# A change to a kernel

A Trainium2 kernel in raw Bass. Each change is traced through the code before it is run; then its result is given, and at the end why.

## The inputs

From the reference program:

~~~python
D_MODEL = 1024
BATCH = 1
SEQ = 256
DEPTH = 1
DEC_BATCH = 8
DEC_SEQ = 1
PAST_LEN = 1024
PAGE_SIZE = 128
CONV_WIDTH = D_MODEL // 4
CONV_K = 3
ATTN_HEAD_DIM = 64
ATTN_HEADS = (D_MODEL - CONV_WIDTH) // ATTN_HEAD_DIM
ATTN_WIDTH = ATTN_HEADS * ATTN_HEAD_DIM
D_MIX = CONV_WIDTH + ATTN_WIDTH
D_IN_PROJ = 3 * CONV_WIDTH + 3 * ATTN_WIDTH
DILATED_PATTERNS = ((128, 1), (512, 4), (2048, 16))
WINDOW_MAX = max(w for w, _ in DILATED_PATTERNS)
ATTN_SCALE = 1.0 / math.sqrt(ATTN_HEAD_DIM)
N_BUCKETS = 32
MAX_DISTANCE = WINDOW_MAX
MEM_TOKENS = 256
MEM_HEADS = 4
MEM_HEAD_DIM = D_MODEL // MEM_HEADS
MEM_WIDTH = MEM_HEADS * MEM_HEAD_DIM
MEM_SCALE = 1.0 / math.sqrt(MEM_HEAD_DIM)
N_EXPERTS = 32
TOP_K = 4
D_FF = D_MODEL
SWIGLU_LIMIT = 7.0
SWIGLU_ALPHA = 1.702
EXPERT_BLOCK = 128
LN_EPS = 1e-5
DEEPNORM_ALPHA = (2 * DEPTH) ** 0.25
DEEPNORM_BETA = (8 * DEPTH) ** -0.25
NEG_INF = -1e30
kernel_name = 'hymba_conv_dilated_attn_moe_decoder_step'
~~~

The reference program's inputs, by name, type and shape:

~~~text
x_prompt: float32 [1, 256, 1024]
x_sample: float32 [8, 1, 1024]
mem_prompt: float32 [1, 256, 1024]
cache_win_k: float32 [1, 8, 1024, 12, 64]
cache_win_v: float32 [1, 8, 1024, 12, 64]
state_conv: float32 [1, 8, 2, 256]
cache_mem_k: float32 [1, 8, 256, 4, 256]
cache_mem_v: float32 [1, 8, 256, 4, 256]
rel_bias_table: float32 [32, 12]
w_in: float32 [1, 1024, 3072]
w_conv: float32 [1, 3, 256]
w_out: float32 [1, 1024, 1024]
ln1_g: float32 [1, 1024]
ln1_b: float32 [1, 1024]
w_mem_q: float32 [1, 1024, 1024]
w_mem_k: float32 [1, 1024, 1024]
w_mem_v: float32 [1, 1024, 1024]
w_mem_o: float32 [1, 1024, 1024]
ln2_g: float32 [1, 1024]
ln2_b: float32 [1, 1024]
w_router: float32 [1, 1024, 32]
b_router: float32 [1, 32]
w_gate_up: float32 [1, 32, 1024, 2048]
b_gate_up: float32 [1, 32, 2048]
w_down: float32 [1, 32, 1024, 1024]
b_down: float32 [1, 32, 1024]
ln3_g: float32 [1, 1024]
ln3_b: float32 [1, 1024]
~~~

## The kernel

This version passes the check below. Parts that the changes do not touch are left out, as marked.

~~~python
import math
from contextlib import ExitStack
import numpy as np
import concourse.bass as bass
from concourse import mybir
F32 = mybir.dt.float32
BF16 = mybir.dt.bfloat16
F32R = mybir.dt.float32r
I32 = mybir.dt.int32
ALU = mybir.AluOpType
ACT = mybir.ActivationFunctionType
AX = mybir.AxisListType
P = 128
D = 1024
DC = D // P
NP_ = 256
NS = 8
T = NP_ + NS
TCH = [(0, P), (P, P), (2 * P, NS)]
CW = 256
H = 12
E = 64
AW = H * E
HP = H // 2
NPROJ = 3 * CW + 3 * AW
MH = 4
MT = 256
NX = 32
TOPK = 4
SLOTS = 64
EPS = 1e-5
ALPHA = 2 ** 0.25
PAST = 1024
PATTERNS = ((128, 1), (512, 4), (2048, 16))
# ... lines 35 to 41 stand in the diff
XSTART = 5
# ... lines 43 to 49 stand in the diff
    return sum(1 for w, s in PATTERNS if 0 <= d <= w and d % s == 0)
def bucket(d):
    half = 16
    if d < half:
# ... lines 54 to 84 left out
def stream():
    s = [("xp", 0)] + [("win", i) for i in range(4)] + [("mp", 0)] + [("win", i) for i in range(4, 12)]
    rows = lambda i: [("qb", i), ("wk", 2 * i), ("wk", 2 * i + 1)]
    s += rows(0) + [("wmv", 0)] + rows(1) + [("wmv", i) for i in range(1, 4)] + rows(2)
    s += [("wmk", i) for i in range(2)] + rows(3) + [("wmk", i) for i in range(2, 4)]
    s += [("wv", b) for b in range(NS)]
# ... lines 91 to 97 stand in the diff
NPRE = len(STREAM)
NATB = (4, 4, 6, 0, 2, 4, 6, 4)
KEYS_AT = (1, 2, 4, 5, 6, 7, 8, 10)
# ... lines 101 to 104 left out
def decoder_layer(nc, x_prompt, x_sample, mem_prompt, cache_win_k, cache_win_v, state_conv, cache_mem_k,
# ... lines 106 to 109 left out
    with ctx:
        def sem(name):
            return ctx.enter_context(nc.semaphore(name))
# ... lines 113 to 119 left out
        arena = ctx.enter_context(nc.sbuf_tensor("arena", [P, ARENA], F32))
# ... lines 121 to 125 left out
        ps = ctx.enter_context(nc.psum_tensor("ps", [P, 8, 512], F32))
        psf = ps[:, :, :].rearrange("p b n -> p (b n)")
# ... lines 128 to 149 left out
        ident = con("ident")
# ... lines 151 to 153 left out
        def tiny(n):
            a = cut[0]
            cut[0] += n
            assert cut[0] <= 700
            return small[:, a:a + n]
        a_xT = region(DC * T)
        xT = view(a_xT, DC, T)
        a_xh = region(3 * D)
        xh = view(a_xh, 3, D)
# ... lines 163 to 173 left out
        mixT = view(a_mix, DC, T)
        a_memT = region(DC * MT)
        memT = view(a_memT, DC, MT)
        memkT = view(a_memT, DC, MT)
        memk_nat = view(a_xh, 2, D)
# ... lines 179 to 208 left out
        gcol, bcol = ([par[:, 6 + DC * (2 * i + j):6 + DC * (2 * i + j) + DC] for i in range(2)] for j in range(2))
# ... lines 210 to 213 left out
        mv = tiny(6).rearrange("p (t n) -> p t n", t=3)
        rstd = tiny(6).rearrange("p (t n) -> p t n", t=3)
        tab = tiny(H)
        tab8 = tiny(NS * H)
        bsm = tiny(2 * H).rearrange("p (c h) -> p c h", c=2)
        brc = tiny(1)
        bself = tiny(1)
        warm = tiny(2)
# ... lines 222 to 227 stand in the diff
        one3 = tiny(NX)
        m0 = a_proj
        xTe = view(m0, DC, P)
# ... lines 231 to 283 left out
        s_half = sem("s_half")
        s_dn = sem("s_dn")
        s_dn_out = sem("s_dn_out")
# ... lines 287 to 291 left out
        s_nat_out = sem("s_nat_out")
        s_nat_act = sem("s_nat_act")
# ... lines 294 to 299 stand in the diff
        s_mr = sem("s_mr")
        s_alpha = sem("s_alpha")
# ... lines 302 to 312 left out
        s_av = sem("s_av")
        s_av_out = sem("s_av_out")
        s_kq = sem("s_kq")
        s_kr = sem("s_kr")
        s_mkT = sem("s_mkT")
        s_mkT_out = sem("s_mkT_out")
# ... lines 319 to 328 left out
        s_sat_out = sem("s_sat_out")
        s_selfw = sem("s_selfw")
        s_selfd = sem("s_selfd")
        s_ln = sem("s_ln")
        s_var = sem("s_var")
        s_sq = sem("s_sq")
        s_xh = sem("s_xh")
        s_lt = sem("s_lt")
        s_lt_out = sem("s_lt_out")
# ... lines 338 to 381 left out
        def arrived(eng, key):
            n = AT[key]
            if key[0] in ("qb", "mqb"):
                if key[0] == "qb":
                    eng.wait_ge(s_spread[key[1]], 16)
                else:
                    eng.wait_ge(s_mq[key[1]], 16)
                return
            eng.wait_ge(landed[n % RING], landed_at(n))
        def slot(key):
            return ring[:, AT[key] % RING, :]
        def quarters(key):
            return slot(key).rearrange("p (k n) -> p k n", k=4)
# ... lines 395 to 399 left out
        def reader_done(eng, n):
            what, i = STREAM[n]
            if what == "xp":
                eng.wait_ge(s_xT, DC)
            elif what == "mp":
# ... lines 405 to 410 stand in the diff
                else:
                    per = 2 if what in ("wmv", "wmk") else 4
                    eng.wait_ge(s_dn, TILE0[what] + per * (i // 2 + 1))
            elif what == "qb":
                eng.wait_ge(s_kq, 2 * i + 2)
            elif what == "wk":
                eng.wait_ge(s_kr, i + 1)
            elif what == "mqb":
                eng.wait_ge(s_kr2, KEYS_IN_TURN.index(2 * i + 1) + 1)
            elif what == "mk":
                eng.wait_ge(s_kr2, KEYS_IN_TURN.index(i) + 1)
            else:
                eng.wait_ge(s_sav, i // 4 + 1 + (2 if what == "mv" else 0))
# ... lines 424 to 433 left out
        def item_arrived(eng, r, m):
            base = 0 if m % ESLOTS < 4 else LBASE[(NPRE + m % ESLOTS - 4) % RING]
            eng.wait_ge(expert_landed(m), 48 * r + (16 * (m // ESLOTS) + 16 + base))
# ... lines 437 to 452 left out
        def _(sp):
# ... lines 454 to 463 left out
            for n, (what, i) in enumerate(STREAM):
# ... lines 465 to 472 left out
                elif what in GROUP0:
                    w = {"win": w_in, "wmk": w_mem_k, "wmv": w_mem_v, "wout": w_out, "wmq": w_mem_q,
                         "wmo": w_mem_o}[what][0]
                    r0, c0 = 512 * (i % 2), 512 * (i // 2)
# ... lines 477 to 553 left out
        def _(pool):
# ... lines 555 to 587 left out
            pool.dma_start(scratch_q, qs_nat[0:NS, 0:AW]).then_inc(s_qscr, 16)
            pool.wait_ge(s_qscr, 16)
# ... lines 590 to 609 left out
            pool.wait_ge(s_dn_out, 32)
            pool.dma_start(mrows(o_mv), memv).then_inc(s_mst, 16)
            pool.dma_start(mrows(o_mk), memk_nat).then_inc(s_mst, 16)
            pool.wait_ge(s_nat_out, 5)
            pool.dma_start(scratch_mq, qs_nat[0:NS, :]).then_inc(s_qscr, 16)
            pool.wait_ge(s_qscr, 32)
            for i in MEM_PAIRS:
                spread("mqb", scratch_mq, D, i, s_mq[i])
            pool.wait_ge(s_kvst, 96)
            pool.dma_start(wr, w_router[0].rearrange("(c p) e -> p c e", p=P)).then_inc(s_late, 16)
            pool.wait_ge(s_dn, 56)
            pool.dma_start(g3[:, 0, :], ln3_g.broadcast_to((P, D))).then_inc(s_g3, 16)
            pool.dma_start(g3[:, 1, :], ln3_b.broadcast_to((P, D))).then_inc(s_g3, 16)
            pool.wait_ge(s_yz, 1)
            pool.dma_start(yb[0:NX], b_down[0].rearrange("e (h n) -> e h n", h=2)).then_inc(s_first, 16)
            for t in range(2):
                pool.wait_ge(s_x2b, t + 1)
# ... lines 627 to 633 stand in the diff
        @block.scalar
        def _(act):
            def x_high(c):
                act.wait_ge(s_xT, c + 1)
                nc.scalar.copy(x_hi[c], ps[:, XBANK[c], 0:T]).then_inc(s_xhi, 1)
            def dense_out(n, dst, width, scale=1.0):
                act.wait_ge(s_dn, n + 1)
                nc.scalar.activation(dst, ps[:, n % 4, 0:width], ACT.Copy, scale=scale).then_inc(s_dn_out, 1)
# ... lines 642 to 653 left out
            def bias_part(i):
                n, half = (2 * NX, NX, 3 * NX)[i // 2], i % 2
# ... lines 656 to 684 left out
            def av_out(h):
                act.wait_ge(s_av, h + 1)
                r = E * (h % 2)
                nc.scalar.copy(mixT[r:r + E, 2 + h // 2, 0:NP_], ps[r:r + E, 7, 0:NP_]).then_inc(s_av_out, 1)
# ... lines 689 to 702 left out
            def sample_exp(k, n, own_score):
# ... lines 704 to 706 left out
                if own_score:
                    nc.scalar.activation(es[0:n, 256:257], ssm[0:n, 0:1], ACT.Exp,
                                         bias=ssm[0:n, 2:3]).then_inc(s_sex, 1)
            def sample_av_out(k, width):
                for g in range(2):
                    act.wait_ge(s_sav, 2 * k + g + 1)
# ... lines 713 to 735 stand in the diff
            sample_exp(0, NS * H, True)
            sample_av_out(0, AW)
            nc.scalar.activation(warm[:, 0:1], con("ones")[:, 0:1], ACT.Sqrt)
# ... lines 739 to 742 left out
            nc.scalar.copy(xh[:, 0, :], psf[:, 3072:4096]).then_inc(s_mqs_out, 1)
            for n in range(40, 48):
                dense_out(n, mqT[:, n - 40, 0:NP_], NP_, 1.0 / 16)
            for h in range(H, H + MH + 2):
# ... lines 747 to 750 left out
                if h >= H + 2:
                    act.wait_ge(s_av, h - 1)
                    j = h - 2 - H
                    nc.scalar.copy(mixT[:, 2 * j:2 * j + 2, 0:NP_],
                                   ps[:, 7, :].rearrange("p (c n) -> p c n", c=2)).then_inc(s_av_out, 1)
# ... lines 756 to 797 left out
        def _(dve):
            own = [0]
            def link(ins):
                own[0] += 1
                ins.then_inc(dve_own, 1)
                dve.wait_ge(dve_own, own[0])
# ... lines 804 to 833 left out
            def rows_out(k, dst, n, width):
                b = NATB[k]
                dve.wait_ge(s_nat, k + 1)
                nc.vector.tensor_copy(dst, psf[0:n, 512 * b:512 * b + width]).then_inc(s_nat_out, 1)
            def bias_rest(n, half, i):
                dve.wait_ge(s_bcut, i)
                cols = slice(D * half, D * half + D)
                nc.vector.tensor_tensor(bgu_f[0:n, cols], bgu_f[0:n, cols], bgu3[0:n, cols],
                                        ALU.subtract).then_inc(s_brest, 1)
# ... lines 843 to 848 left out
            for c in range(DC):
                dve.wait_ge(s_mT, c + 1)
                nc.vector.tensor_copy(memT[:, c, :], ps[:, 4 + c % 4, 0:MT]).then_inc(s_mT_out, 1)
# ... lines 852 to 855 left out
            low_parts(11, 12)
            link(nc.vector.tensor_tensor(one3[0:3 * NX, :], ident[0:3 * NX, 0:NX], ident[0:3 * NX, NX:2 * NX],
# ... lines 858 to 863 stand in the diff
            u = proj[:, GC0:GC0 + 2, :]
            link(nc.vector.tensor_tensor(u, u, proj[:, HH0:HH0 + 2, :], ALU.mult))
            low_parts(12, 13)
            nc.vector.tensor_copy(ur[:, :, 0:NS], u[:, :, NP_:T]).then_inc(s_conv, 1)
            nc.vector.tensor_copy(ur[:, :, NS:NS + 2], u[:, :, NP_ - 2:NP_]).then_inc(s_conv, 1)
# ... lines 869 to 884 left out
            def key_sums(kk, width, heads, b, n_products, done):
# ... lines 886 to 889 left out
                nc.vector.tensor_reduce(dst, src, AX.X, ALU.add).then_inc(done, 1)
# ... lines 891 to 901 left out
            nc.vector.tensor_copy(beforeb, con("before")).then_inc(s_low, 1)
# ... lines 903 to 910 left out
            def head_max(h):
# ... lines 912 to 917 left out
                for c, (a, z, w) in enumerate(((0, 128, 128), (128, 384, 0))):
                    nc.vector.tensor_tensor_reduce(lg[:, b, a:z], ps[:, 4 + b, a:z], bias_of(h)[:, w:256], 1.0, -3e38,
                                                   ALU.add, ALU.max, mx[:, b, c:c + 1]).then_inc(dve_own, 1)
                    own[0] += 1
                dve.wait_ge(dve_own, own[0])
                nc.vector.tensor_scalar(nm[:, b, :], mx[:, b, :], -1.0, None, ALU.mult).then_inc(s_nm, 1)
# ... lines 924 to 930 left out
            def key_scores(b):
                arrived(dve, ("mqb", b // 2))
                arrived(dve, ("mk", b))
                for c in range(2):
                    for h in range(MH):
                        k = halves(("mk", b))[:, c, MT * h:MT * h + MT]
                        q = slot(("mqb", b // 2))[:, (b % 2) * D + MT * h:(b % 2) * D + MT * h + MT]
                        to = (c * NS + b) * MH + h
                        ins = nc.vector.tensor_tensor_reduce(k, k, q, 1.0, 0.0, ALU.mult, ALU.add,
                                                             ssc[:, to:to + 1])
                ins.then_inc(s_kr2, 1)
            for step in range(H):
# ... lines 943 to 945 left out
                if step in KEYS_AT:
                    b = KEYS_AT.index(step)
# ... lines 948 to 956 stand in the diff
                    dve.wait_ge(s_selfw, 32)
                    link(nc.vector.tensor_tensor(sself[0:n, :], sself[0:n, :], bself[0:n, :], ALU.add))
                dve.wait_ge(s_sT, k + 1)
                link(nc.vector.tensor_reduce(ssm[0:n, 1:2], ps[0:n, 4, 0:256], AX.X, ALU.max))
                if k == 0:
                    link(nc.vector.tensor_copy(ssm[0:n, 0:1], sself[0:n, :]))
                    link(nc.vector.tensor_tensor(ssm[0:n, 1:2], ssm[0:n, 1:2], ssm[0:n, 0:1], ALU.max))
                nc.vector.tensor_scalar(ssm[0:n, 2:3], ssm[0:n, 1:2], -1.0, None, ALU.mult).then_inc(s_snm, 1)
                dve.wait_ge(s_sex, 2 if k == 0 else 3)
                if k == 0:
                    link(nc.vector.tensor_tensor(ssm[0:n, 3:4], ssm[0:n, 3:4], es[0:n, 256:257], ALU.add))
# ... lines 968 to 973 stand in the diff
                dve.wait_ge(s_spT, k + 1)
                if k == 0:
                    nc.vector.tensor_tensor(selfw[0:NS, 0:n], ps[0:NS, 6, 0:n], con("own")[0:NS, :],
                                            ALU.mult).then_inc(s_spT_out, 1)
                nc.vector.tensor_copy(pts[:, :, 0:n], ps[:, 5, 0:2 * n].rearrange("p (c n) -> p c n", c=2)).then_inc(
                    s_spT_out, 1)
            def sample_pick(k):
                for g in range(2):
                    dve.wait_ge(s_sat, 2 * k + g + 1)
                    base = 2048 + 1024 * g
                    c0 = NP_ + 4 * g
                    for c in range(HP if k == 0 else DC):
                        lanes = psf[:, base + P * c:base + P * c + P].rearrange("p (l h) -> p h l", l=4)
                        if k == 0:
                            for i in range(2):
                                r = E * i
                                nc.vector.tensor_copy(mixT[r:r + E, 2 + c, c0:c0 + 4],
# ... lines 991 to 1005 stand in the diff
                    if j == 0:
                        between()
                dve.wait_ge(dve_own, own[0])
                link(nc.vector.bn_aggr(mv[0:n, t, :], stats[0:n, t, :]))
# ... lines 1010 to 1016 stand in the diff
                                                   ALU.mult, ALU.mult).then_inc(s_mr, 1)
# ... lines 1018 to 1029 stand in the diff
                    n = TCH[t][1]
                    stats_of(2, i, t, LASTB[t])
                    if i:
                        nc.vector.scalar_tensor_tensor(
                            yo[0:n, t, :], psf[0:n, 512 * LASTB[t]:512 * LASTB[t] + D], mv[0:n, t, 0:1],
                            g3[0:n, 0, :], ALU.subtract, ALU.mult).then_inc(s_g3d, 1)
                    scale_of(2, i, t, i == 0)
                    if i:
# ... lines 1038 to 1054 stand in the diff
                s_nat_out, 1)
            for b in KEYS_IN_TURN[:KEYS_FIRST]:
                key_scores(b)
            def mem_head_max(h):
# ... lines 1059 to 1063 left out
                nc.vector.tensor_scalar(nm[:, b, :], mx[:, b, :], -1.0, None, ALU.mult).then_inc(s_nm, 1)
            mem_parts = ((0, 256), (256, 512))
            mem_head_max(H)
            for h in range(H, H + MH):
# ... lines 1068 to 1078 stand in the diff
                ins = nc.vector.memset(tl, 0.0)
                if tl is not yb:
                    own[0] += 1
# ... lines 1082 to 1085 left out
            nc.vector.tensor_scalar(lgTs[0:NX, :], ps[0:NX, 0, 0:T], brc[0:NX, :], None, ALU.add).then_inc(
# ... lines 1087 to 1103 left out
            for t in range(3):
                own[0] += 1
                nc.vector.tensor_tensor_scan(cum[:, t, :], con("ones")[:, 0:NX], eqm[:, t, :], left[:, t:t + 1],
                                             ALU.mult, ALU.add).then_inc(dve_own, 1)
# ... lines 1108 to 1212 left out
        def _(pe):
            mm = nc.tensor.matmul
            tp = nc.tensor.transpose
# ... lines 1216 to 1222 left out
            for c in range(DC):
# ... lines 1224 to 1229 left out
                tp(ps[:, b, NP_:T], xh[0:NS, 2, cols], ident[0:NS, 0:NS]).then_inc(s_xT, 1)
            def turn_memory():
# ... lines 1232 to 1234 left out
                for c in range(DC):
# ... lines 1236 to 1238 left out
                    tp(ps[:, 4 + c % 4, P:2 * P], m2_[:, 1, P * c:P * c + P], ident).then_inc(s_mT, 1)
            def small_turns():
# ... lines 1241 to 1249 left out
                for c in range(2):
                    tp(ps[:, 6, 16 * c:16 * c + 16], xh[0:2 * NS, 0, P * c:P * c + P], ident[0:2 * NS, 0:2 * NS])
                pe.wait_ge(s_par, 16 * 6)
                n_par = 6 + 4 * DC
                tp(ps[:, 6, 32:32 + n_par], par_rows[0:n_par, :], ident[0:n_par, 0:n_par]).then_inc(s_bt, 1)
# ... lines 1255 to 1261 stand in the diff
                n0 = TILE0[what] + count * (i // 2)
                for j in range(count):
                    n = n0 + j
                    if i % 2 == 0 and n >= 4:
                        pe.wait_ge(s_dn_out, n - 3)
                    out, lhs, rhs = tiles[j]
                    for k in range(4):
                        kk = 4 * (i % 2) + k
# ... lines 1270 to 1277 stand in the diff
                         lambda w, k, kk: x[:, kk, 0:width]) for j in range(4)]
            def token_rows(x):
# ... lines 1280 to 1282 left out
            def win_half(i):
                for p in (2 * i, 2 * i + 1):
                    pe.wait_ge(s_wlo, p + 1)
                    for j in range(4):
                        n = 4 * (i // 2) + j
                        if p % 4 == 0 and n >= 4:
                            pe.wait_ge(s_dn_out, n - 3)
# ... lines 1290 to 1296 left out
                        if p % 4 == 3:
                            ins.then_inc(s_dn, 1)
# ... lines 1299 to 1331 left out
            def scores(h):
# ... lines 1333 to 1338 left out
                mm(ps[:, b, P:3 * P], q[:, P:2 * P], k[:, 0:2 * P], start=True, stop=True).then_inc(s_sc, 1)
# ... lines 1340 to 1346 left out
            def values(h):
                pe.wait_ge(s_pt_out, h + 1)
                if h >= 1:
                    pe.wait_ge(s_av_out, h)
# ... lines 1351 to 1358 left out
            for step in range(H + 2):
# ... lines 1360 to 1363 left out
                if step >= 2:
                    values(step - 2)
# ... lines 1366 to 1393 stand in the diff
                if k == 0:
# ... lines 1395 to 1400 stand in the diff
                    for a in range(0, width, 512):
                        z = min(a + 512, width)
                        for t in terms:
                            for lane in range(4):
                                b = 4 * g + lane
                                if a == 0 and t == 0:
                                    arrived(pe, (vv, b))
                                out = psf[32 * lane:32 * lane + 32, 2048 + 1024 * g + a:2048 + 1024 * g + z]
                                if t < 2:
                                    w = pts[:, t, heads * b:heads * b + 32]
                                    v = halves((vv, b))[:, t, a:z]
                                else:
                                    w = selfw[0:NS, heads * b:heads * b + 32]
# ... lines 1414 to 1451 stand in the diff
                    arrived(pe, ("wmq", i))
                    w = quarters(("wmq", i))
                    for k in range(4):
                        ins = mm(ps[32 * k:32 * k + 32, 6 + i // 2, :], xT[:, 4 * (i % 2) + k, SROWS:SROWS + 32],
                                 w[:, k, :], start=(i % 2 == 0), stop=(i % 2 == 1), skip_group_check=True)
                ins.then_inc(s_mqs, 1)
            def sum_sample_queries():
                pe.wait_ge(s_mqs_out, 1)
                pe.wait_ge(s_pick, 1)
# ... lines 1461 to 1469 left out
            pe.wait_ge(s_dn_out, 48)
            for h in range(H, H + MH + 2):
# ... lines 1472 to 1482 left out
                if 1 <= j <= MH:
                    pe.wait_ge(s_pn, 2 * h)
                    pe.wait_ge(s_pt_out, h - 1)
                    for qc in range(2):
                        for mc in range(2):
                            ins = tp(ps[:, 6, MT * mc + P * qc:MT * mc + P * qc + P],
                                     lg[:, (h - 1) % 2, MT * qc + P * mc:MT * qc + P * mc + P], ident)
                    ins.then_inc(s_pt, 1)
                if j >= 2:
                    pe.wait_ge(s_pt_out, h - 1)
                    pe.wait_ge(s_av_out, h - 2)
                    for ec in range(2):
                        c0 = MT * (j - 2) + P * ec
                        for mc in range(2):
# ... lines 1497 to 1506 stand in the diff
                ins = mm(ps[0:NX, 0, 0:T], wr[:, c, :], xT[:, c, :], start=(c == 0), stop=(c == 7))
            ins.then_inc(s_rt, 1)
            def x2_rows(t):
                (t0, n), b = TCH[t], (4, 6, 2)[t]
# ... lines 1511 to 1551 left out
            def gate_up(r, k, it):
                a = k % 2
                for c in range(-1, 8):
# ... lines 1555 to 1560 left out
                    for gu in range(2):
                        for j in range(2):
                            ins = mm(ps[64 * j:64 * j + 64, 6 * a + gu, :], x,
                                     w[:, D * gu + 512 * j:D * gu + 512 * j + 512], start=(c < 0), stop=(c == 7),
                                     skip_group_check=True)
# ... lines 1566 to 1582 left out
            def down(r, k):
                for i in range(4):
                    item_arrived(pe, r, ITEM_AT[k, 8 + i])
                    w = expert_slot(ITEM_AT[k, 8 + i]).rearrange("p (k n) -> p k n", k=2)
                    for kk in range(2):
                        m = 2 * i + kk
                        x = actT[:, m % 4, 64 * (m // 4):64 * (m // 4) + 64]
                        for j in range(2):
                            half = j if k % 2 == 0 else 1 - j
# ... lines 1592 to 1594 left out
            def scatter(it, c):
                half = c // 4
# ... lines 1597 to 1617 left out
            def sum_turned(t, half):
                t0, n = TCH[t]
                for c in range(4 * half, 4 * half + 4):
                    a = 512 * LASTB[t] + P * c
                    mm(psf[0:n, a:a + P], xT[:, c, t0:t0 + n], ident, start=(c % 4 == 0), stop=False,
                       skip_group_check=True)
# ... lines 1624 to 1653 left out
            for t in LORDER:
                t0, n = TCH[t]
# ... lines 1656 to 1683 left out
~~~

## The check

Each version is built for the chip and then run in the instruction-level simulator with its race detector on. The run must end, and the outputs must be finite and agree with the reference within bounds. A version can fail by a data race, a semaphore race, a deadlock, NaN or inf, wrong values, a read of memory that it has not written, or a refusal by the build. The simulator fills memory that was never written with NaN and refuses most reads of bytes that still belong to an earlier tile.

## Change 1, to the kernel above

~~~diff
--- before.py
+++ after.py
@@ -35,7 +35,7 @@
 NEG = -1e30
 RING = 12
 SHIFTS = 16
-ROWB = (4, 6, 0)
+ROWB = (4, 0)
 LASTB = (6, 2, 0)
 LORDER = (1, 0, 2)
 XBANK = (4, 5, 6, 7, 0, 1, 2, 3)
@@ -43,7 +43,7 @@
 BIAS_PARTS = (3, 5, 7, 9, 11, 13)
 MEM_PAIRS = (2, 0, 3, 1)
 KEYS_IN_TURN = (4, 5, 0, 1, 6, 7, 2, 3)
-KEYS_FIRST = 5
+KEYS_FIRST = 2
 SROWS = NP_ + NS - 32
 GB0, GC0, HH0, Q0, K0, V0 = 0, 2, 4, 6, 12, 18
 def reach(d):
@@ -91,7 +91,7 @@
     s += [("wout", i) for i in range(4)] + [("wmq", i) for i in range(4)]
     for i in MEM_PAIRS:
         s += [("mqb", i), ("mk", 2 * i), ("mk", 2 * i + 1)]
-    s += [("mv", b) for b in range(NS)] + [("wmo", i) for i in range(4)]
+    s += [("mv", b) for b in range(4)] + [("wmo", i) for i in range(4)] + [("mv", b) for b in range(4, NS)]
     return s
 STREAM = stream()
 AT = {key: n for n, key in enumerate(STREAM)}
@@ -222,6 +222,11 @@
         sself = tiny(1)
         dself = tiny(H)
         pick_s = tiny(NS)
+        mean_w = tiny(P)
+        squares_s = tab8[:, 0:DC * NS].rearrange("p (c n) -> p c n", c=DC)
+        sums_s = tab8[:, DC * NS:(DC + 2) * NS].rearrange("p (k n) -> p k n", k=2)
+        part_s = xh[:, 2, :]
+        x_s = xT[:, :, NP_:T]
         a_low = a_small + cut[0]
         tiny(P)
         beforeb, onesb = (arena[:, a_low + 64 * i:a_low + 64 * i + 64].bitcast(BF16) for i in range(2))
@@ -294,6 +299,17 @@
         s_qscr = sem("s_qscr")
         s_mq = [sem(f"s_mq{i}") for i in range(4)]
         s_kr2 = sem("s_kr2")
+        s_sd = sem("s_sd")
+        s_part = sem("s_part")
+        s_pk = sem("s_pk")
+        s_sx = sem("s_sx")
+        s_sm = sem("s_sm")
+        s_sx2 = sem("s_sx2")
+        s_sv = sem("s_sv")
+        s_sve = sem("s_sve")
+        s_svq = sem("s_svq")
+        s_xs = sem("s_xs")
+        s_mw = sem("s_mw")
         s_mqs = sem("s_mqs")
         s_mqs_out = sem("s_mqs_out")
         s_pick = sem("s_pick")
@@ -405,6 +421,8 @@
                 eng.wait_ge(s_mT, DC)
             elif what == "win":
                 piece_used(eng, 2 * i + 1)
+            elif what in ("wout", "wmo"):
+                eng.wait_ge(s_sd, 1 if what == "wout" else 2)
             elif what in GROUP0:
                 if i % 2 == 0:
                     eng.wait_ge(s_half, GROUP0[what] + i // 2 + 1 - GROUP0["wmv"])
@@ -627,7 +645,7 @@
                 nc.gpsimd.tensor_tensor(x3[:, t, 2, :], rest[:, t, :], x3[:, t, 1, :], ALU.subtract).then_inc(s_x3, 1)
             y1 = yo[:, LORDER[0], :]
             pool.wait_ge(s_g3, 32)
-            pool.wait_ge(s_xh, 7)
+            pool.wait_ge(s_xh, 5)
             nc.gpsimd.tensor_tensor(y1, y1, g3[:, 0, :], ALU.mult).then_inc(s_y1, 1)
             pool.wait_ge(s_y1, 1)
             nc.gpsimd.tensor_tensor(y1, y1, g3[:, 1, :], ALU.add).then_inc(s_y1, 1)
@@ -713,23 +731,26 @@
                     nc.scalar.copy(avs[:, g, 0:width], psf[:, 2048 + 1024 * g:2048 + 1024 * g + width]).then_inc(
                         s_sav_out, 1)
             def layer_norm(k):
-                for t, (_, n) in enumerate(TCH):
-                    act.wait_ge(s_var, 3 * k + t + 1)
-                    nc.scalar.activation(rstd[0:n, t, 0:1], rstd[0:n, t, 0:1], ACT.Sqrt).then_inc(s_sq, 1)
-                    act.wait_ge(s_mr, 3 * k + t + 1)
-                    nc.scalar.activation(xh[0:n, t, :], psf[0:n, 512 * ROWB[t]:512 * ROWB[t] + D], ACT.Identity,
-                                         bias=mv[0:n, t, 1:2], scale=rstd[0:n, t, 1:2]).then_inc(s_xh, 1)
+                for t in range(2):
+                    act.wait_ge(s_var, 2 * k + t + 1)
+                    nc.scalar.activation(rstd[:, t, 0:1], rstd[:, t, 0:1], ACT.Sqrt).then_inc(s_sq, 1)
+                    act.wait_ge(s_mr, 2 * k + t + 1)
+                    nc.scalar.activation(xh[:, t, :], psf[:, 512 * ROWB[t]:512 * ROWB[t] + D], ACT.Identity,
+                                         bias=mv[:, t, 1:2], scale=rstd[:, t, 1:2]).then_inc(s_xh, 1)
                 for c in range(0, DC, 2):
+                    if c == 6:
+                        act.wait_ge(s_sve, k + 1)
+                        nc.scalar.activation(sums_s[:, 0, :], sums_s[:, 0, :], ACT.Sqrt).then_inc(s_svq, 1)
                     act.wait_ge(s_lt, DC * k + c + 1)
-                    nc.scalar.activation(xT[:, c, :], ps[:, 2 + c % 4, 0:T], ACT.Identity, bias=bcol[k][:, c:c + 1],
-                                         scale=gcol[k][:, c:c + 1]).then_inc(s_lt_out, 1)
+                    nc.scalar.activation(xT[:, c, 0:NP_], ps[:, 2 + c % 4, 0:NP_], ACT.Identity,
+                                         bias=bcol[k][:, c:c + 1], scale=gcol[k][:, c:c + 1]).then_inc(s_lt_out, 1)
             def last_layer_norm():
                 for i, t in enumerate(LORDER):
                     n = TCH[t][1]
-                    act.wait_ge(s_var, 6 + i + 1)
+                    act.wait_ge(s_var, 4 + i + 1)
                     nc.scalar.activation(rstd[0:n, t, 0:1], rstd[0:n, t, 0:1], ACT.Sqrt).then_inc(s_sq, 1)
                     if i == 0:
-                        act.wait_ge(s_mr, 6 + 1)
+                        act.wait_ge(s_mr, 4 + 1)
                         nc.scalar.activation(yo[0:n, t, :], psf[0:n, 512 * LASTB[t]:512 * LASTB[t] + D],
                                              ACT.Identity, bias=mv[0:n, t, 1:2], scale=rstd[0:n, t, 1:2]).then_inc(
                                                  s_xh, 1)
@@ -858,6 +879,10 @@
                                          ALU.add))
             link(nc.vector.tensor_tensor(one3[0:3 * NX, :], one3[0:3 * NX, :], ident[0:3 * NX, 2 * NX:3 * NX],
                                          ALU.add))
+            nc.vector.memset(mean_w, 1.0 / D).then_inc(s_mw, 1)
+            link(nc.vector.tensor_tensor(pick_s, ident[:, 24:32], ident[:, 56:64], ALU.add))
+            link(nc.vector.tensor_tensor(pick_s, pick_s, ident[:, 88:96], ALU.add))
+            nc.vector.tensor_tensor(pick_s, pick_s, ident[:, 120:128], ALU.add).then_inc(s_pick, 1)
             dve.wait_ge(s_dn_out, 6)
             dve.wait_ge(s_par, 16 * 6)
             dve.wait_ge(s_bt_out, 5)
@@ -948,9 +973,6 @@
                     key_products(b)
                     key_sums("wk", AW, H, b, b + 1, s_kr)
                 head_norm(step, ((0, 128), (128, 384)))
-            for c in range(DC):
-                dve.wait_ge(s_mkT, c + 1)
-                nc.vector.tensor_copy(memkT[:, c, :], ps[:, 4 + c % 4, 0:MT]).then_inc(s_mkT_out, 1)
             def sample_softmax(k, heads):
                 n = NS * heads
                 if k == 0:
@@ -968,6 +990,8 @@
                 link(nc.vector.reciprocal(ssm[0:n, 4:5], ssm[0:n, 3:4]))
                 w = 257 if k == 0 else 256
                 nc.vector.tensor_scalar(es[0:n, 0:w], es[0:n, 0:w], ssm[0:n, 4:5], None, ALU.mult).then_inc(s_spn, 1)
+            def sample_turned(k, heads):
+                n = NS * heads
                 link(nc.vector.memset(pts, 0.0))
                 if k == 0:
                     link(nc.vector.memset(selfw, 0.0))
@@ -991,15 +1015,15 @@
                                                       lanes[r:r + E, 2 * c + i, :]).then_inc(s_sat_out, 1)
                         else:
                             nc.vector.tensor_copy(mixT[:, c, c0:c0 + 4], lanes[:, c // 2, :]).then_inc(s_sat_out, 1)
-            def residual(n0):
-                for n in range(n0, n0 + DC):
+            def residual(n0, a, z):
+                for n in range(n0 + a, n0 + z):
                     dve.wait_ge(s_dn, n + 1)
-                    x = xT[:, n - n0, :]
-                    nc.vector.scalar_tensor_tensor(x, x, ALPHA, ps[:, n % 4, 0:T], ALU.mult, ALU.add).then_inc(
+                    x = xT[:, n - n0, 0:NP_]
+                    nc.vector.scalar_tensor_tensor(x, x, ALPHA, ps[:, n % 4, 0:NP_], ALU.mult, ALU.add).then_inc(
                         s_dn_out, 1)
             def stats_of(k, i, t, bank, between=lambda: None):
                 n = TCH[t][1]
-                dve.wait_ge(s_ln, 3 * k + i + 1)
+                dve.wait_ge(s_ln, 2 * k + i + 1)
                 for j in range(2):
                     own[0] += 1
                     nc.vector.bn_stats(stats[0:n, t, 6 * j:6 * j + 6], ps[0:n, bank + j, :]).then_inc(dve_own, 1)
@@ -1010,7 +1034,7 @@
                 nc.vector.tensor_scalar(rstd[0:n, t, 0:1], mv[0:n, t, 1:2], EPS, None, ALU.add).then_inc(s_var, 1)
             def scale_of(k, i, t, shift):
                 n = TCH[t][1]
-                dve.wait_ge(s_sq, 3 * k + i + 1)
+                dve.wait_ge(s_sq, 2 * k + i + 1)
                 link(nc.vector.reciprocal(rstd[0:n, t, 1:2], rstd[0:n, t, 0:1]))
                 if shift:
                     nc.vector.scalar_tensor_tensor(mv[0:n, t, 1:2], mv[0:n, t, 0:1], -1.0, rstd[0:n, t, 1:2],
@@ -1018,12 +1042,42 @@
             def layer_norm(k):
                 stats_of(k, 0, 0, ROWB[0])
                 stats_of(k, 1, 1, ROWB[1], lambda: scale_of(k, 0, 0, True))
-                stats_of(k, 2, 2, ROWB[2], lambda: scale_of(k, 1, 1, True))
-                scale_of(k, 2, 2, True)
-                for c in range(1, DC, 2):
+                dve.wait_ge(s_sd, k + 1)
+                if k == 1:
+                    dve.wait_ge(s_qscr, 32)
+                for half in range(2):
+                    nc.vector.tensor_copy(part_s[:, 512 * half:512 * half + 512], ps[:, 6 + half, :]).then_inc(
+                        s_part, 1)
+                    if half == 0:
+                        scale_of(k, 1, 1, True)
+                def scaled_out(c):
                     dve.wait_ge(s_lt, DC * k + c + 1)
-                    nc.vector.tensor_scalar(xT[:, c, :], ps[:, 2 + c % 4, 0:T], gcol[k][:, c:c + 1],
+                    nc.vector.tensor_scalar(xT[:, c, 0:NP_], ps[:, 2 + c % 4, 0:NP_], gcol[k][:, c:c + 1],
                                             bcol[k][:, c:c + 1], ALU.mult, ALU.add).then_inc(s_lt_odd, 1)
+                tokens = lambda v: v.unsqueeze(1).broadcast_to((P, DC, NS))
+                channels = lambda v: v.unsqueeze(2).broadcast_to((P, DC, NS))
+                dve.wait_ge(s_pk, k + 1)
+                link(nc.vector.scalar_tensor_tensor(x_s, x_s, ALPHA,
+                                                    ps[:, 6, 0:DC * NS].rearrange("p (c n) -> p c n", c=DC),
+                                                    ALU.mult, ALU.add))
+                nc.vector.tensor_reduce(sums_s[:, 0, :], x_s.rearrange("p c n -> p n c"), AX.X, ALU.add).then_inc(
+                    s_sx, 1)
+                scaled_out(1)
+                dve.wait_ge(s_sm, k + 1)
+                link(nc.vector.tensor_tensor(x_s, x_s, tokens(ps[:, 6, 64:64 + NS]), ALU.subtract))
+                link(nc.vector.tensor_tensor(squares_s, x_s, x_s, ALU.mult))
+                nc.vector.tensor_reduce(sums_s[:, 1, :], squares_s.rearrange("p c n -> p n c"), AX.X,
+                                        ALU.add).then_inc(s_sx2, 1)
+                scaled_out(3)
+                dve.wait_ge(s_sv, k + 1)
+                nc.vector.tensor_scalar(sums_s[:, 0, :], ps[:, 6, 72:72 + NS], EPS, None, ALU.add).then_inc(s_sve, 1)
+                scaled_out(5)
+                dve.wait_ge(s_svq, k + 1)
+                link(nc.vector.reciprocal(sums_s[:, 0, :], sums_s[:, 0, :]))
+                link(nc.vector.tensor_tensor(x_s, x_s, tokens(sums_s[:, 0, :]), ALU.mult))
+                link(nc.vector.tensor_tensor(x_s, x_s, channels(gcol[k]), ALU.mult))
+                nc.vector.tensor_tensor(x_s, x_s, channels(bcol[k]), ALU.add).then_inc(s_xs, 1)
+                scaled_out(7)
             def last_layer_norm():
                 dve.wait_ge(s_g3, 32)
                 for i, t in enumerate(LORDER):
@@ -1038,17 +1092,22 @@
                         dve.wait_ge(s_g3d, i)
                         nc.vector.scalar_tensor_tensor(yo[0:n, t, :], yo[0:n, t, :], rstd[0:n, t, 1:2],
                                                        g3[0:n, 1, :], ALU.mult, ALU.add).then_inc(s_yo, 1)
+            def memory_keys(c0):
+                for c in range(c0, c0 + 4):
+                    dve.wait_ge(s_mkT, c + 1)
+                    nc.vector.tensor_copy(memkT[:, c, :], ps[:, 4 + c % 4, 0:MT]).then_inc(s_mkT_out, 1)
+            memory_keys(0)
             dve.wait_ge(s_kr, NS)
             sc4 = ssc[:, 0:2 * NS * H].rearrange("p (c b h) -> p c b h", c=2, b=NS)
             for c in range(2):
                 nc.vector.tensor_tensor(sc4[:, c], sc4[:, c], bsm[:, c, :].unsqueeze(1).broadcast_to((P, NS, H)),
                                         ALU.add).then_inc(s_ss, 1)
+            memory_keys(4)
             sample_softmax(0, H)
+            residual(32, 0, 4)
+            sample_turned(0, H)
             sample_pick(0)
-            link(nc.vector.tensor_tensor(pick_s, ident[:, 24:32], ident[:, 56:64], ALU.add))
-            link(nc.vector.tensor_tensor(pick_s, pick_s, ident[:, 88:96], ALU.add))
-            nc.vector.tensor_tensor(pick_s, pick_s, ident[:, 120:128], ALU.add).then_inc(s_pick, 1)
-            residual(32)
+            residual(32, 4, 8)
             layer_norm(0)
             dve.wait_ge(s_nat, 8)
             nc.vector.tensor_scalar(qs_nat[0:NS, :], psf[0:NS, 2048:2048 + D], 1.0 / 16, None, ALU.mult).then_inc(
@@ -1068,11 +1127,15 @@
                 head_norm(h, mem_parts)
                 if h + 1 < H + MH:
                     mem_head_max(h + 1)
-                if h > H:
-                    key_scores(KEYS_IN_TURN[KEYS_FIRST + h - H - 1])
+                key_scores(KEYS_IN_TURN[KEYS_FIRST + h - H])
+            for b in KEYS_IN_TURN[KEYS_FIRST + MH:]:
+                key_scores(b)
+            residual(48, 0, 2)
             sample_softmax(1, MH)
+            residual(48, 2, 4)
+            sample_turned(1, MH)
             sample_pick(1)
-            residual(48)
+            residual(48, 4, 8)
             layer_norm(1)
             dve.wait_ge(s_kvst, 96)
             for tl in (lgt, posm, gat, SelT, yb):
@@ -1255,7 +1318,7 @@
             def stay_awake(n, out):
                 for _ in range(n):
                     mm(out, ident, ident, start=True, stop=True)
-            def dense_half(what, i, tiles):
+            def dense_half(what, i, tiles, behind=None):
                 arrived(pe, (what, i))
                 w = quarters((what, i))
                 count = len(tiles)
@@ -1270,8 +1333,10 @@
                         ins = mm(out(n), lhs(w, k, kk), rhs(w, k, kk), start=(kk == 0), stop=(kk == 7))
                     if i % 2:
                         ins.then_inc(s_dn, 1)
-                if i % 2 == 0:
-                    ins.then_inc(s_half, 1)
+                    if i % 2 == 0 and j == count - 1:
+                        ins.then_inc(s_half, 1)
+                    if behind and j in behind:
+                        behind[j]()
             def columns(x, width=T):
                 return [(lambda n: ps[:, n % 4, 0:width],
                          lambda w, k, kk, j=j: w[:, k, P * j:P * j + P],
@@ -1366,28 +1431,28 @@
                 f = FILL.get(step)
                 if f is not None:
                     dense_half("wmv" if f < 4 else "wmk", f % 4, token_rows(memT))
-            pe.wait_ge(s_dn_out, 32)
-            for c in range(DC):
-                if c == 0:
-                    pe.wait_ge(s_av_out, H)
-                if c >= 4:
-                    pe.wait_ge(s_mkT_out, c - 3)
-                for m in range(2):
-                    ins = tp(ps[:, 4 + c % 4, P * m:P * m + P], memk_nat[:, m, P * c:P * c + P], ident)
-                ins.then_inc(s_mkT, 1)
-            def sample_attention(k, heads, vv, width):
+            def memory_keys(c0):
+                pe.wait_ge(s_dn_out, 32)
+                pe.wait_ge(s_av_out, H)
+                for c in range(c0, c0 + 4):
+                    if c >= 4:
+                        pe.wait_ge(s_mkT_out, c - 3)
+                    for m in range(2):
+                        ins = tp(ps[:, 4 + c % 4, P * m:P * m + P], memk_nat[:, m, P * c:P * c + P], ident)
+                    ins.then_inc(s_mkT, 1)
+            def scores_turned(k, heads):
                 n = NS * heads
                 if k == 0:
                     pe.wait_ge(s_mkT_out, DC)
                     pe.wait_ge(s_ss, 2)
                 else:
                     pe.wait_ge(s_av_out, H + MH)
-                    stay_awake(4, ps[:, 7, 0:P])
                     pe.wait_ge(s_kr2, NS)
                 for c in range(2):
                     ins = tp(ps[0:n, 4, P * c:P * c + P], ssc[:, n * c:n * c + n], ident)
                 ins.then_inc(s_sT, 1)
-                stay_awake(6, ps[:, 5, 0:P])
+            def sample_probs(k, heads):
+                n = NS * heads
                 pe.wait_ge(s_spn, k + 1)
                 for c in range(2):
                     ins = tp(ps[:, 5, n * c:n * c + n], es[0:n, P * c:P * c + P], ident[0:n, 0:n])
@@ -1395,6 +1460,7 @@
                     ins = mm(ps[0:NS, 6, 0:n], es[0:n, 256:257].broadcast_to((n, NS)), ident[0:n, 0:n],
                              start=True, stop=True)
                 ins.then_inc(s_spT, 1)
+            def sample_values(k, heads, vv, width):
                 pe.wait_ge(s_spT_out, 2 if k == 0 else 3)
                 for g in range(2):
                     terms = [0, 1, 2] if k == 0 else [0, 1]
@@ -1414,38 +1480,68 @@
                                     v = vs_nat[0:NS, a:z]
                                 ins = mm(out, w, v, start=(t == 0), stop=(t == terms[-1]))
                     ins.then_inc(s_sav, 1)
+            def sample_values_turned(k, width):
                 for g in range(2):
                     pe.wait_ge(s_sav_out, 2 * k + g + 1)
                     for c in range(width // P):
                         a = 2048 + 1024 * g + P * c
                         ins = tp(psf[:, a:a + P], avs[:, g, P * c:P * c + P], ident)
                     ins.then_inc(s_sat, 1)
-            sample_attention(0, H, "wv", AW)
-            pe.wait_ge(s_sat_out, 2 * H)
-            for i in range(4):
-                dense_half("wout", i, columns(mixT))
+            memory_keys(0)
+            out_columns = columns(mixT, NP_)
+            dense_half("wout", 0, out_columns)
+            memory_keys(4)
+            scores_turned(0, H)
+            dense_half("wout", 1, out_columns)
+            sample_probs(0, H)
+            sample_values(0, H, "wv", AW)
+            dense_half("wout", 2, out_columns)
+            sample_values_turned(0, AW)
+            dense_half("wout", 3, out_columns)
+            def sample_dense(k, what):
+                pe.wait_ge(s_sat_out, 2 * H + 2 * DC * k)
+                for i in range(4):
+                    w = quarters((what, i))
+                    for j in range(4):
+                        ins = mm(ps[32 * j:32 * j + 32, 6 + i // 2, :], mixT[:, 4 * (i % 2) + j, SROWS:SROWS + 32],
+                                 w[:, j, :], start=(i % 2 == 0), stop=(i % 2 == 1), skip_group_check=True)
+                ins.then_inc(s_sd, 1)
+            def sample_columns(k):
+                pe.wait_ge(s_part, 2 * k + 2)
+                pe.wait_ge(s_pick, 1)
+                for c in range(DC):
+                    ins = mm(ps[:, 6, NS * c:NS * c + NS], part_s[:, P * c:P * c + P], pick_s, start=True, stop=True)
+                ins.then_inc(s_pk, 1)
             def layer_norm(k):
                 pe.wait_ge(s_dn_out, 40 if k == 0 else 56)
-                for t, (t0, n) in enumerate(TCH):
+                for t in range(2):
                     b = ROWB[t]
                     for c in range(DC):
-                        ins = tp(psf[0:n, 512 * b + P * c:512 * b + P * c + P], xT[:, c, t0:t0 + n], ident)
+                        ins = tp(psf[:, 512 * b + P * c:512 * b + P * c + P], xT[:, c, P * t:P * t + P], ident)
                     ins.then_inc(s_ln, 1)
-                for t, (t0, n) in enumerate(TCH):
-                    pe.wait_ge(s_xh, 3 * k + t + 1)
+                sample_dense(k, "wout" if k == 0 else "wmo")
+                for t in range(2):
+                    pe.wait_ge(s_xh, 2 * k + t + 1)
                     for c in range(4):
-                        ins = tp(ps[:, 2 + c, t0:t0 + n], xh[0:n, t, P * c:P * c + P], ident[0:n, 0:n])
-                        if t == 2:
+                        ins = tp(ps[:, 2 + c, P * t:P * t + P], xh[:, t, P * c:P * c + P], ident)
+                        if t == 1:
                             ins.then_inc(s_lt, 1)
-                    if t < 2:
-                        stay_awake(4, ps[:, 2, 384:512])
+                    if t == 0:
+                        sample_columns(k)
+                pe.wait_ge(s_mw, 1)
+                pe.wait_ge(s_sx, k + 1)
+                mm(ps[:, 6, 64:64 + NS], mean_w, sums_s[:, 0, :], start=True, stop=True).then_inc(s_sm, 1)
                 for c in range(4, DC):
                     pe.wait_ge(s_lt_odd if c % 2 else s_lt_out, 4 * k + (c - 4) // 2 + 1)
-                    for t, (t0, n) in enumerate(TCH):
-                        ins = tp(ps[:, 2 + c % 4, t0:t0 + n], xh[0:n, t, P * c:P * c + P], ident[0:n, 0:n])
+                    for t in range(2):
+                        ins = tp(ps[:, 2 + c % 4, P * t:P * t + P], xh[:, t, P * c:P * c + P], ident)
                     ins.then_inc(s_lt, 1)
+                    if c == 5:
+                        pe.wait_ge(s_sx2, k + 1)
+                        mm(ps[:, 6, 72:72 + NS], mean_w, sums_s[:, 1, :], start=True, stop=True).then_inc(s_sv, 1)
                 pe.wait_ge(s_lt_out, 4 * k + 4)
                 pe.wait_ge(s_lt_odd, 4 * k + 4)
+                pe.wait_ge(s_xs, k + 1)
             layer_norm(0)
             def sample_queries():
                 for i in range(4):
@@ -1497,10 +1593,14 @@
                             ins = mm(ps[:, 7, NP_ * ec:NP_ * ec + NP_], memv[:, mc, c0:c0 + P],
                                      pt[:, h % 2, MT * mc:MT * mc + MT], start=(mc == 0), stop=(mc == 1))
                     ins.then_inc(s_av, 1)
-            sample_attention(1, MH, "mv", D)
-            pe.wait_ge(s_sat_out, 2 * H + 2 * DC)
-            for i in range(4):
-                dense_half("wmo", i, columns(mixT))
+            def after_scores():
+                sample_probs(1, MH)
+            def after_probs():
+                sample_values(1, MH, "mv", D)
+            dense_half("wmo", 0, out_columns)
+            dense_half("wmo", 1, out_columns, {1: lambda: scores_turned(1, MH), 3: after_scores})
+            dense_half("wmo", 2, out_columns, {0: after_probs})
+            dense_half("wmo", 3, out_columns, {0: lambda: sample_values_turned(1, D)})
             layer_norm(1)
             pe.wait_ge(s_late, 16)
             for c in range(DC):
~~~

### Trace

1. The diff in order.
- `ROWB` drops its second entry, 6; `KEYS_FIRST` goes 5 to 2.
- Stream tail becomes mv 0-3, wmo 0-3, mv 4-7.
- New small names are `mean_w`, `squares_s` and `sums_s` over `tab8`, `part_s` over `xh[:, 2, :]`, and `x_s` over `xT`.
- Eleven new semaphores.
- `reader_done` for wout and wmo waits on `s_sd`.
- Pool waits `s_xh` 5.
- ACT and DVE layer norms cover two row tiles; `s_var`, `s_sq`, `s_mr` and `s_ln` are renumbered.
- `mean_w` and `pick_s` are made early.
- DVE gets a sample path on bank 6, split residuals, split memory keys and moved key scores.
- PE gets `behind` hooks, split sample attention, `sample_dense` (banks 6, 7), `sample_columns` and the mean matmuls. wout and wmo are interleaved with sample attention.

2. Small space. `mean_w` adds 128 columns under `assert cut[0] <= 700`. The total cannot be formed from the printed lines. `tab8` holds 96 columns; `squares_s` takes 0 to 63 and `sums_s` 64 to 79, so both fit. The last use of `tab8` as a table is in left-out lines.

3. Counts. Two tiles per norm give `s_var`, `s_sq`, `s_mr`, `s_ln` and `s_xh` 4 after two norms. The last norm waits at 4+i+1, and Pool's wait for its first tile is 5. These agree.

4. Ring of 12. Number wout0 as 0: wmq 4-7, mqb2 8, mk4 9, mk5 10, mqb0 11, mk0 12, mk1 13, mqb3 14, mk6 15, mk7 16, mqb1 17, mk2 18, mk3 19, mv0-3 20-23, wmo 24-27, mv4-7 28-31. mk0 needs `s_sd` 1, which PE gives inside `layer_norm(0)`. Does DVE need mk0 before that? Its first two keys are 4 and 5, in items 8 to 10, after `layer_norm(0)`. wmo2 (26) replaces mqb3 (14) and needs `s_kr2` 6; mv5 replaces mqb1 and needs 8. DVE reaches 2+4=6 in the head loop and 8 right after, before `residual(48, 0, 2)`. No cycle.

5. First sample section. DVE runs `memory_keys(0)`, bias, `memory_keys(4)`, softmax, `residual(32, 0, 4)`, `sample_turned`. PE gives tiles 32 to 35 in wout1, before `sample_probs`. wout2 starts tile 36 after `s_dn_out` 33, and tile 39 after 36; all come from `residual(32, 0, 4)`, which waits on nothing later. It progresses.

6. Norm banks. `layer_norm(0)` transposes into banks 4 and 5 before `sample_dense` waits `s_sat_out`. Could DVE still be reading `lanes` from bank 4? PE waits `s_dn_out` 40, whose last four come from `residual(32, 4, 8)`, issued after `sample_pick(0)`; the Trainium skill calls VectorE's queue strict FIFO. Ordered. Banks 6 and 7 are covered by `s_sat_out` 24, from 2*H increments.

7. Sample norm handshakes. `sample_columns` waits `s_part` 2k+2, so bank 6 is free again before it is overwritten. Its output `[128, 64]` is `p c n`, as DVE views it. The mean goes to columns 64 to 71 after `s_sx`, the variance to 72 to 79 after `s_sx2`. PE's c=5 needs `s_lt_odd` 4k+1, which `scaled_out(1)` gives before DVE waits `s_sm`. `scaled_out(5)` needs `s_lt` 8k+6, incremented before PE waits `s_sx2`. ACT's c=6 wait on `s_sve` needs DVE past `s_sv`, which PE reaches after `s_lt_out` 4k+1. No loop. `mean_w` is 1/D and the matmul sums partitions, so mean and variance are right.

8. `pick_s` picks rows 24 to 31 of each 32-row group. `SROWS` is 232, so the last eight of 32 tokens are 256 to 263. Correct, and `s_pick` is waited for.

9. wout inputs. `dense_half("wout", 0, out_columns)` reads `mixT[:, 0:4, 0:256]`. `memory_keys(0)` before it waits `pe.wait_ge(s_av_out, H)`, so all attention columns are in place. The convolution chunks' writer is in left-out lines.

10. wmo inputs, the same question. The old order put `sample_attention(1, ...)` first, with `pe.wait_ge(s_av_out, H + MH)`, that is 16. That wait now sits in `scores_turned(1, MH)`. Where does it run? In `{1: lambda: scores_turned(1, MH), 3: after_scores}` of half 1, so after tile j=1.

11. Run PE from the head loop's end. At h=17, j=5: `pe.wait_ge(s_av_out, h - 2)` is 15, then the matmuls increment `s_av` to 16. ACT at h=17 waits `s_av` 16 and copies bank 7 into `mixT[:, 6:8, 0:NP_]` (its j=3), raising `s_av_out` to 16. PE goes on to wmo half 0: tiles 48 to 51 wait `s_dn_out` 45 to 48, and 48 was already waited for before the loop. It reads kk 0 to 3, written by `s_av_out` 14. Safe.

12. Half 1: `arrived(pe, ("wmo", 1))`, then, since i is odd, no `s_dn_out` wait. Tile j=0 runs kk 4, 5, 6, 7 with rhs `x[:, kk, 0:width]`, that is `mixT[:, 4, 0:256]` to `mixT[:, 7, 0:256]`. Tile j=1 repeats them. Only then does `behind[1]` wait for 16. Chunks 4 and 5 are covered by 15; chunks 6 and 7 are not.

13. Could another wait carry the order? wmo1 replaces mk1 (13), freed by `s_kr2` 4, a DVE count from the head loop that does not depend on ACT's last copy. The last copy needs PE's own last `s_av`, so no wait made before it helps, and every line between it and tile j=0 is printed except the SP loader's left-out ones. The 16 matmuls of half 0 give ACT time, but that is not an order. This is a read of SBUF unordered with ACT's write.

14. Remaining places. Later wmo halves: tile 55 of half 2 needs `s_dn_out` 52, given by `residual(48, 2, 4)` after softmax, whose inputs come in half 1. `sample_values(1)` needs `s_spT_out` 3 from `sample_turned`, after tiles 50 and 51 exist. No deadlock. Bank 7 holding the last head's values is rewritten only in `sample_values`, after the wait for 16.

15. Weighing. Counts, ring and bank reuse hold where printed. One defect stands: the first two tiles of wmo half 1 read `mixT` chunks 6 and 7 before anything orders ACT's last attention copy. By time the data has probably landed, so values would likely be right, but a detector that follows semaphores should report it. The forecast is a data race; the small-space assertion and left-out lines are the lesser uncertainty.

Verdict before the run: it fails with a data race (chance of passing: 12 in 100).

### Result

The version failed with a data race.

~~~text
RaceCondition: Single-core race (core 0)
READ(arena) without proper synchronization with prior op WRITE(arena) which is Activation instruction #160, but this READ is only synchronized with Activation instructions through #159.
Prior Instruction I-1581 : ACT TensorCopy wait:S[s_av]>=16 out=[dt.float32@arena_set+17105:[[19886, 128], [264, 2], [1, 256]]] in=[dt.float32@ps_set+3584:[[4096, 128], [1, 512]]]  update:S[s_av_out]++1
Current Instruction I-4088 :  PE Matmult out=[dt.float32@ps_set:[[4096, 128], [1, 256]]] in=[dt.float32@arena_set+17105:[[19886, 128], [1, 256]], dt.float32@ring_set+15360:[[24576, 128], [1, 128]]] start_tensor_calc=False stop_tensor_calc=False tile_size=(128, 128) tile_position=(0, 0) 
~~~

## Trying a fix

Step 12 found this fault. I-1581 is ACT's last head copy, raising s_av_out to 16. I-4088 reads the same 17105 (chunk 6), with ring offset 15360 = 7*2048+2*512: k=2, j=0 of wmo half 1. PE holds only #159; the wait for H + MH must precede this half.

~~~diff
--- before.py
+++ after.py
@@ -1599,4 +1599,5 @@
                 sample_values(1, MH, "mv", D)
             dense_half("wmo", 0, out_columns)
+            pe.wait_ge(s_av_out, H + MH)
             dense_half("wmo", 1, out_columns, {1: lambda: scores_turned(1, MH), 3: after_scores})
             dense_half("wmo", 2, out_columns, {0: after_probs})
~~~

The wait for 16 now precedes every PE read of chunks 6 and 7; half 0 reads chunks 0 to 3, already covered by 15. PE has issued the matmuls that raise s_av to 16, so ACT's copy can finish and no loop forms. No count or space changes. The remaining risk is a second fault hidden behind this one, likely in left-out readers of the sample columns of xT, now written by DVE, or in the expert ring's counts. Chance of passing: 77 in 100.

The patched version failed with a data race.

~~~text
RaceCondition: Single-core race (core 0)
WRITE(arena) without proper synchronization with prior op WRITE(arena) which is DVE instruction #440, but this WRITE is only synchronized with DVE instructions through #439. The current op is SDMA packets on SWDGE queue 0 (qPoolDynamic) engines 0,1,2,3,4,5,6,7,8,9,10,11,12,13,14,15 (#49 on engine 0).
Prior Instruction I-2315 : DVE TensorCopy wait:S[s_sat]>=3 out=[dt.float32@arena_set+15777:[[19886, 128], [1, 4]]] in=[dt.float32@ps_set+2048:[[4096, 128], [32, 4]]]  update:S[s_sat_out]++1
Current Instruction I-1241 :  PL DMACopy out=[dt.float32@arena_set+15073:[[19886, 128], [1, 1024]]] in=[dt.float32@in_ln3_b_dram_set:[[0, 128], [1, 1024]]] queue=qPoolDynamic mode=Copy oob_is_err=True cce_op=AluOpType.bypass single_packet=False ant_dge_precooked=False  update:S[s_g3]+=16
~~~

### A second try, on top of the first

The first fault is gone, and another that it hid now shows. Chunk 6 of mixT starts at 17105, so chunk 0 starts at 17105 - 6*264 = 15521. DVE's I-2315, with s_sat 3, writes 15777 = 15521 + 256: sample_pick(1), column 256. Pool's I-1241 loads ln3_b into g3[:, 1, :], 15073 to 16096, over chunks 0 and 1 and part of 2. Pool waits only for s_dn 56. The old PE waited for s_sat_out before all wmo tiles; the change finishes them without it and waits in sample_dense, which then reads columns 232 to 263. A repair must order the load after both sample_pick(1) and that read. The wait for s_sd 2 does both: its increment follows s_sat_out 40 and the last read. Moving only the s_sat_out wait would leave that read open.

~~~diff
--- before.py
+++ after.py
@@ -637,4 +637,5 @@
             pool.dma_start(wr, w_router[0].rearrange("(c p) e -> p c e", p=P)).then_inc(s_late, 16)
             pool.wait_ge(s_dn, 56)
+            pool.wait_ge(s_sd, 2)
             pool.dma_start(g3[:, 0, :], ln3_g.broadcast_to((P, D))).then_inc(s_g3, 16)
             pool.dma_start(g3[:, 1, :], ln3_b.broadcast_to((P, D))).then_inc(s_g3, 16)
~~~

Pool's two loads now follow PE's last read of mixT and, through s_sat_out 40, DVE's last writes. PE reaches s_sd 2 in layer_norm(1) after s_dn 56, and no printed wait on that path needs these loads; g3 is first needed by the last norm, so no loop is seen. No total changes. A further fault may show in parts not yet reached, such as the left-out router, expert loads or readers of xT, which keeps the forecast moderate. Chance of passing: 74 in 100.

The patched version passed the check.

The run passed and confirms both added waits together; neither hunk was tested alone after the last try, and the patched version was not run on a chip. It cures both faults. The wait also holds the load of `g3[:, 0, :]`, which by the printed addresses ends at column 15072, before `mixT` begins at 15521; `s_sd` 2 makes `s_dn` 56 redundant. "every PE read of chunks 6 and 7" is too wide: wout reads them earlier. "Pool waits only for s_dn 56" omits `pool.wait_ge(s_kvst, 96)` and others.

## Why change 1 failed

The Trainium skill ("Trainium Architecture — The Big Picture") says that engines synchronise only through semaphores, so a wait orders only what its count covers. Before the change, `sample_attention(1, ...)` held the wait for `H + MH` and the wait for `s_sat_out` also stood before all wmo work. When other engines wrote and read the bytes, with no barrier between, a load into them needs a count that follows their last write and last read. A chip would be exposed too; how often it would go wrong was not measured.

The trace in hindsight. The forecast was right. Step 12 decided it, with step 11 giving 15 against 16 and step 13 excluding another order. Step 15's "One defect stands" is shown false: the trace passed over Pool's `pool.wait_ge(s_dn, 56)` before the `g3` loads, and the second run stopped there. That count no longer covered `sample_pick(1)`, nor the reads of `sample_dense(1, "wmo")`. Step 15's "values would likely be right" remains not run. Step 2 (small space) and step 9 (the convolution chunks' writer) rested on left-out lines; the build getting through settles the assertion in step 2, and the passing run reports no fault in step 9's reads. Steps 3, 5, 7 and 14 on counts and deadlock hold: the patched version keeps those handshakes and ran to the end.

To carry over. When a block holding a semaphore wait is split or moved into a callback behind other work, list every read that it used to guard, and check chunk by chunk that the highest count already waited for covers the reads now issued before it. Do the same for other engines that reuse those bytes after a count that the old wait stood in front of.
